# A change to a kernel

A Trainium2 kernel in Tile. Each change is traced through the code before it is run; then its result is given, and at the end why.

## The inputs

From the reference program:

~~~python
D_MODEL = 1024
BATCH = 1
SEQ = 512
DEPTH = 1
GRID_W = 64
D_MIX = 256
N_BRANCH = 4
EPS = 1e-6
HY_ORDER = 2
HY_SHORT = 3
HY_BANDS = 16
HY_EMB = 2 * HY_BANDS + 1
HY_FFN = 64
HY_TARGET = 1e-2
HY_FAST_DECAY = 0.3
HY_SLOW_DECAY = 1.5
FN_GROUPS = 4
MLA_HEADS = 4
MLA_NOPE = 64
MLA_ROPE = 32
MLA_V = 64
MLA_Q_RANK = 256
MLA_KV_RANK = 128
ROPE_THETA = 10000.0
Q_BLOCK = 128
NA_HEADS = 4
NA_HEAD_DIM = D_MIX // NA_HEADS
NA_WIN_R = 8
NA_WIN_C = 16
N_EXPERTS = 16
EC_CAPACITY_FACTOR = 2
D_FF_EXPERT = 1024
PLE_DIM = 256
HY_COLS = 3 * D_MIX
FN_COLS = D_MIX
NA_COLS = 3 * D_MIX
GATE_COLS = N_BRANCH * D_MODEL
IN_SIZES = (HY_COLS, FN_COLS, MLA_Q_RANK, MLA_KV_RANK, MLA_ROPE, NA_COLS, GATE_COLS)
IN_COLS = sum(IN_SIZES)
kernel_name = "hybrid_hyena_fnet_mla_natten_ec_moe_encoder"
~~~

The reference program's inputs, by name, type and shape:

~~~text
x: float32 [1, 512, 1024]
p: float32 [1, 1, 512, 256]
norm1_g: float32 [1, 1024]
w_in: float32 [1, 1024, 6304]
b_gate: float32 [1, 4096]
hy_conv_w: float32 [1, 3, 768]
hy_conv_b: float32 [1, 768]
hf_w1: float32 [1, 33, 64]
hf_b1: float32 [1, 64]
hf_freq: float32 [1, 2, 64]
hf_w2: float32 [1, 64, 64]
hf_b2: float32 [1, 64]
hf_w3: float32 [1, 64, 1024]
hy_skip: float32 [1, 2, 256]
q_norm_g: float32 [1, 256]
w_uq: float32 [1, 256, 384]
kv_norm_g: float32 [1, 128]
w_ukv: float32 [1, 128, 512]
rpb: float32 [1, 4, 15, 31]
w_br: float32 [1, 4, 256, 1024]
w_out: float32 [1, 1024, 1024]
norm2_g: float32 [1, 1024]
w_router: float32 [1, 1024, 16]
w_e_gate: float32 [1, 16, 1024, 1024]
w_e_up: float32 [1, 16, 1024, 1024]
w_e_down: float32 [1, 16, 1024, 1024]
norm3_g: float32 [1, 1024]
w_ple_gate: float32 [1, 1024, 1024]
w_ple_proj: float32 [1, 256, 1024]
final_g: float32 [1024]
~~~

## The kernel

This version passes the check below. Parts that the changes do not touch are left out, as marked.

~~~python
import math
from contextlib import ExitStack, contextmanager, nullcontext
import numpy as np
import concourse.bass as bass
from concourse import mybir
F32 = mybir.dt.float32
F32R = mybir.dt.float32r
I32 = mybir.dt.int32
U32 = mybir.dt.uint32
AF = mybir.ActivationFunctionType
ALU = mybir.AluOpType
AX = mybir.AxisListType
PSUM = bass.MemoryType.PSUM
DRAM = bass.MemoryType.DRAM
D = 1024
T = 512
R, C = 8, 64
EPS = 1e-6
NEG = -1.0e30
TWO_PI_1 = 6.28125
TWO_PI_2 = float(np.float32(2 * math.pi - 6.28125))
TWO_PI_3 = float(np.float32(2 * math.pi - 6.28125 - float(np.float32(2 * math.pi - 6.28125))))
MAGIC = 12582912.0
PI_CLAMP = 3.1415925
TP = np.arange(T)
NAT = (TP % R) * C + TP // R
PAR = np.array([r * C + 2 * c2 + par for par in range(2) for c2 in range(32) for r in range(8)])
BIG = 10
HEAP = 26
MB = 11
NP = 14
LP = 100
FN = (2, 4)
XW = (0, 3)
SQP = (0, 1, 2, 4, 6)
PW = (2, 3)
KS = 4
WARM = 3
SOLO = (14, 15)
NEARLY = 8
SM = {}
def _smalls_layout():
    off = 0
    for name, n in (("g1", 8), ("bg", 32), ("cw0", 6), ("cw1", 6), ("cw2", 6), ("cb", 6), ("sk", 4), ("qg", 2),
                    ("kg", 1), ("g3", 8), ("g2", 8), ("fr0", 1), ("fr1", 1), ("fb1", 1), ("fb2", 1)):
        SM[name] = (off, n)
        off += n
    return off
NSM = _smalls_layout()
def shape_constants():
# ... lines 51 to 74 left out
    c["c_rope"] = np.stack([np.tile(co, (4, 1)), np.tile(si, (4, 1))], axis=1)
# ... lines 76 to 88 left out
    masks = []
    for typ, c0, k0, nk in ((0, 0, 0, 24), (1, 16, 8, 32), (2, 48, 40, 24)):
        cq = c0 + cl
        cs = np.clip(cq - 8, 0, 48)
        ck = k0 + np.arange(nk)
        ok = (ck[None, :] >= cs[:, None]) & (ck[None, :] < cs[:, None] + 16)
        masks.append(np.repeat(np.where(ok, 0.0, NEG), 8, axis=1))
# ... lines 96 to 98 left out
    c["c_nat"] = np.tile(NAT[None, :], (128, 1))
    return {k: np.ascontiguousarray(v, dtype=np.float32) for k, v in c.items()}
def layouts(inp):
# ... lines 102 to 132 left out
    def put(name, v):
        off, n = SM[name]
        v = np.asarray(v).reshape(n, -1).T
        sm[:v.shape[0], off:off + n] = v
# ... lines 137 to 154 left out
    o["g2b"] = a["norm2_g"]
    o["gfb"] = a["final_g"][None]
    o["p"] = a["p"][0, 0]
    o["w_router"] = a["w_router"][0].reshape(8, 128, 16).transpose(1, 0, 2)
# ... lines 159 to 167 left out
def in_order(tc, nc, mark, engine):
    last, on = None, False
    for i in list(nc.cur_bb.bb.instructions):
        if on and i.engine == engine:
            if last is not None:
                tc.add_manual_dep(i, last.name, mybir.DependencyInfo(
                    mybir.DependencyClass.NoSync, mybir.DependencyReason.DATA), reason="in order")
            last = i
        on = on or i is mark
def body(tc, nc, A, out):
    with ExitStack() as ctx:
        _body(ctx, tc, nc, A, out)
def _body(ctx, tc, nc, A, out):
    act, dve, pool, pe, sp = nc.scalar, nc.vector, nc.gpsimd, nc.tensor, nc.sync
    p0 = ctx.enter_context(tc.tile_pool(name="p0", bufs=1))
    dram = ctx.enter_context(tc.tile_pool(name="dram", bufs=1, space=DRAM))
    psum = ctx.enter_context(tc.tile_pool(name="psum", bufs=1, space=PSUM))
    NBANK = {"mm": 2, "pj": 1, "y": 1, "b": 2, "t": 2}
    def ps(tag):
        return psum.tile([128, 512], F32, name=f"ps_{tag}", tag=tag, bufs=NBANK[tag])
    sm = p0.tile([128, NSM], F32, name="sm")
    act.dma_start(sm, A["sm"])
    ident = p0.tile([128, 128], F32, name="ident")
    ones = p0.tile([128, 1], F32, name="ones")
    dve.memset(ones, 1.0)
    rfil = p0.tile([128, 4], F32, name="rfil")
    tiny = ctx.enter_context(tc.tile_pool(name="tiny", bufs=1))
    rbs = p0.tile([128, 512], F32, name="rbs")
    def S(name, i=0):
        o, n = SM[name]
        return sm[:, o + i:o + i + 1]
    act.activation(rfil[:, 0:1], ones, AF.Sin, scale=ones)
    dve.memset(rbs, 0.0)
    warm = ps("y")
    for i in range(WARM):
        pe.matmul(warm, rbs[:, 0:128], rbs, start=True, stop=True)
    hbg = p0.tile([128, 32], F32, name="hbg")
    dve.tensor_scalar(hbg, sm[:, SM["bg"][0]:SM["bg"][0] + 32], 0.5, None, op0=ALU.mult)
    def small(n, tag, dt=F32, bufs=8):
        return tiny.tile([128, 16], dt, name=tag, tag=tag, bufs=bufs)[:, :n]
    def rows(ap, b):
        return bass.AP(tensor=ap.tensor, offset=ap.offset + b * 16 * D, ap=[[D, 16], [C * D, 8], [1, D]])
    def rstd(v, scale, out=None, tag="r"):
        n = v.shape[1]
        ve = small(n, tag + "v", bufs=2)
        dve.tensor_scalar(ve, v, scale, EPS, op0=ALU.mult, op1=ALU.add)
        i = small(n, tag + "i", I32, bufs=2)
        dve.tensor_scalar(i, ve.bitcast(I32), 1, None, op0=ALU.arith_shift_right)
# ... lines 216 to 230 left out
    def row_bcast(r, tag="b"):
        p = ps(tag)
        for b in range(4):
            pe.matmul(p[:, b * 128:(b + 1) * 128], r[:, b:b + 1].to_broadcast([128, 128]), ident,
                      start=True, stop=True)
        return p
    ring = ctx.enter_context(tc.tile_pool(name="ring", bufs=6))
    mpool = ctx.enter_context(tc.tile_pool(name="mp", bufs=1))
    def MT(name, dt=F32):
        return mpool.tile([128, 512], dt, name=name, tag="m", bufs=MB)
    def YT(name, dt=F32R):
        return mpool.tile([128, 512], dt, name=name, tag="y", bufs=8)
    ctxL = ctx.enter_context(ExitStack())
    ctxR = ctx.enter_context(ExitStack())
    hpool = ctxL.enter_context(tc.tile_pool(name="hT", bufs=1))
    wsp = ctxL.enter_context(tc.tile_pool(name="wsplit", bufs=2))
    gp = ctxL.enter_context(tc.tile_pool(name="gp", bufs=1))
    rb = ctxL.enter_context(tc.tile_pool(name="rb", bufs=4))
    ctxB = ctxR.enter_context(ExitStack())
    pin = ctxB.enter_context(tc.tile_pool(name="pin", bufs=8, side="right"))
    heap = ctxB.enter_context(tc.tile_pool(name="heap", bufs=HEAP, side="right"))
    def H(name, dt=F32):
        return heap.tile([128, 512], dt, name=name, tag="h")
    def PIN(name):
        return pin.tile([128, 512], F32, name=name, tag="p")
    def U_():
        return gp.tile([128, 528], F32, name="U", tag="U", bufs=2)
    wq = {}
    def wload(key, src):
        t = ring.tile([128, 1024], F32, name="w", tag="w")
        sp.dma_start(t, src)
        wq[key] = t
    def wsplit(key):
        raw = wq.pop(key)
        hi = wsp.tile([128, 1024], F32R, name="whi", tag="whi")
        act.copy(hi, raw)
        lo = wsp.tile([128, 1024], F32R, name="wlo", tag="wlo")
        (pool if key in PW else dve).tensor_sub(lo, raw, hi.bitcast(F32))
        return hi, lo
    def split(name, v, alloc=H, eng=dve):
        n, w = v.shape
        hi = (YT if name == "ht" else alloc)(name + "h", F32R)[0:n, 0:w]
        lo = (YT if name == "P" else MT if name == "M" else alloc)(name + "l", F32R)[0:n, 0:w]
        act.copy(hi, v)
        eng.tensor_sub(lo, v, hi.bitcast(F32))
        return hi, lo
    def mms(p, w, ws, m, ms, start, stop):
        mm3(p, w[0][:, ws], w[1][:, ws], m[0][:, ms], m[1][:, ms], start, stop)
# ... lines 279 to 284 left out
    hhi = [hpool.tile([128, 512], F32R, name=f"hhi{k}") for k in range(8)]
    hlo = [hpool.tile([128, 512], F32R, name=f"hlo{k}") for k in range(8)]
    xt_ = []
    for i in range(4):
        t = ring.tile([128, 1024], F32, name="w", tag="w")
# ... lines 290 to 294 left out
    for k in range(8):
        x = xt_[k // 2][:, (k % 2) * 512:(k % 2 + 1) * 512]
        act.activation(hhi[k], x, AF.Copy, scale=S("g1", k))
        dve.scalar_tensor_tensor(hlo[k], x, S("g1", k), hhi[k].bitcast(F32), op0=ALU.mult, op1=ALU.subtract)
        if k == 1:
# ... lines 300 to 302 left out
    for k in range(8):
        x = xt_[k // 2][:, (k % 2) * 512:(k % 2 + 1) * 512]
        s2 = H("sq")
        if k in SQP:
            pool.tensor_mul(s2, x, x)
        else:
            act.activation(s2, x, AF.Square)
# ... lines 310 to 317 left out
    for i in range(4):
        t = YT("win", F32)
        sp.dma_start(t, A["c_win"][:, i])
        win.append(t)
# ... lines 322 to 333 left out
    def sin_layer(p, fr, fb):
        a = H("sa")[0:64]
        dve.tensor_scalar(a, p, S(fb)[0:64], S(fr)[0:64], op0=ALU.add, op1=ALU.mult)
        k = H("sk")[0:64]
        dve.tensor_scalar(k, a, 1.0 / (2 * math.pi), MAGIC, op0=ALU.mult, op1=ALU.add)
        dve.tensor_scalar(k, k, MAGIC, None, op0=ALU.subtract)
        for c in (TWO_PI_1, TWO_PI_2, TWO_PI_3):
            dve.scalar_tensor_tensor(a, k, -c, a, op0=ALU.mult, op1=ALU.add)
        dve.tensor_scalar(a, a, PI_CLAMP, -PI_CLAMP, op0=ALU.min, op1=ALU.max)
        act.activation(a, a, AF.Sin)
        return a
    def mm3(p, whi, wlo, mhi, mlo, start, stop):
        pe.matmul(p, whi, mhi, start=start, stop=False)
        pe.matmul(p, whi, mlo, start=False, stop=False)
        pe.matmul(p, wlo, mhi, start=False, stop=stop)
    def proj(whi, wlo, tag="mm"):
        p = ps(tag)
        for k in range(8):
            s = slice(k * 128, (k + 1) * 128)
            mm3(p, whi[:, s], wlo[:, s], hhi[k], hlo[k], k == 0, k == 7)
        return p
    def proj_in(m, dst, view=None):
        p = proj(*(w01[m] if m < 2 else wsplit(m)), "pj" if m == 2 else "mm")
        if view is None:
            dve.tensor_mul(dst, p, rbs)
        else:
            dve.tensor_mul(view(dst), p.rearrange("p (c a r) -> p a c r", a=2, r=8),
                           rbs.rearrange("p (c a r) -> p a c r", a=2, r=8))
    UC = []
    for m in range(6):
        U = U_()
# ... lines 365 to 369 left out
        t1 = H("c1")
        act.activation(t1, U[:, 8:520], AF.Identity, bias=S("cb", m), scale=S("cw1", m))
        dve.scalar_tensor_tensor(t1, U[:, 0:512], S("cw0", m), t1, op0=ALU.mult, op1=ALU.add)
        uc = H("uc")
# ... lines 374 to 391 left out
    for i in range(4):
# ... lines 393 to 399 left out
        P_, M_, Q_ = H("P"), H("M"), H("Q")
        for o in range(2):
# ... lines 402 to 404 left out
            act.activation(fb[o], fb[o], AF.Square)
            pool.tensor_add(Q_[:, s], fb[o][:, 0:256], fb[o][:, 256:512])
        if i:
            pool.tensor_add(Q_, Q_, Qs)
        Qs = Q_
        Pt.append(split("P", P_, eng=dve))
# ... lines 411 to 414 left out
    KR, KI = [], []
    for fc in range(2):
        fs = slice(fc * 128, (fc + 1) * 128)
        fi = slice(256 + fc * 128, 256 + (fc + 1) * 128)
        for src, sl, dst in ((Pt, fs, KR), (Mt, fi, KI)):
            pr = []
            for par in (1, 0):
# ... lines 422 to 424 left out
                if par:
                    od = H("od")
                    act.copy(od, p)
            kk = [MT("K0"), MT("K1")]
            dve.tensor_add(kk[0], p, od)
            dve.tensor_sub(kk[1], p, od)
# ... lines 431 to 439 left out
    def long_conv(z, o):
# ... lines 441 to 483 left out
        for c in range(2):
# ... lines 485 to 493 left out
            t = H("cv")
            act.activation(t, p, AF.Identity, bias=0.0, scale=rfil[:, o * 2 + c:o * 2 + c + 1])
            dve.scalar_tensor_tensor(t, z[c], S("sk", o * 2 + c), t, op0=ALU.mult, op1=ALU.add)
            res.append(t)
        return res
    Y = {}
    @contextmanager
    def later(n):
        c = tc.cur_priority
        tc.cur_priority = c + n
        yield
        if n:
            tc.cur_priority = c
    def put_y(n, c, t):
        hi = YT("yh")
        act.copy(hi, t)
        lo = YT("yl")
        dve.tensor_sub(lo, t, hi.bitcast(F32))
        Y[n, c] = hi, lo
# ... lines 513 to 526 left out
    M = [MT(f"M{d}") for d in range(8)]
    first = [True] * 8
    def gates(n):
        wbr = []
        for d in range(8):
            wload(("g", n, d), A["w_in"][18 + n * 8 + d])
            t = rb.tile([128, 256], F32, name="wb", tag="wb")
            sp.dma_start(t, A["w_br"][n * 8 + d])
            wbr.append(t)
        for d in range(8):
            bh = rb.tile([128, 256], F32R, name="bh", tag="bh", bufs=2)
            act.copy(bh, wbr[d])
            bl = rb.tile([128, 256], F32R, name="bl", tag="bl", bufs=2)
            dve.tensor_sub(bl, wbr[d], bh.bitcast(F32))
            p = proj(*wsplit(("g", n, d)))
            g = gp.tile([128, 512], F32, name="sg", tag="sg", bufs=3)
            dve.tensor_mul(g, p, rbs)
            act.activation(g, g, AF.Tanh, bias=hbg[:, n * 8 + d:n * 8 + d + 1], scale=0.5)
            q = ps("pj")
            for c in range(2):
                s = slice(c * 128, (c + 1) * 128)
# ... lines 548 to 562 left out
    BM = {}
    for typ, (m0, nk, mt, mo) in enumerate(((64, 192, 0, 0), (0, 256, 0, 192), (0, 192, 1, 0))):
        for pair in range(2):
            t = H("BM")
            for hh in range(2):
                pool.tensor_add(t[:, hh * nk:(hh + 1) * nk], rpb[pair][:, hh * 256 + m0:hh * 256 + m0 + nk],
                                mk[mt][:, mo:mo + nk])
            BM[typ, pair] = t
# ... lines 571 to 591 left out
    KB = ((0, 24, 0), (8, 32, 1), (24, 32, 1), (40, 24, 2))
    PIECES = (((0, 64, 0, 0), (64, 192, 1, 0)), ((0, 128, 1, 0), (128, 256, 2, 0)),
              ((0, 128, 2, 0), (128, 256, 3, 0)), ((0, 128, 3, 0), (128, 192, 0, 64)))
    for pair in range(2):
        py = ps("y")
        for b in range(4):
            k0, nkc, typ = KB[b]
            nk = nkc * 8
            if b % 2 == 0:
# ... lines 601 to 710 left out
    V = [H("V0"), H("V1")]
# ... lines 712 to 718 left out
    for pair in range(2):
        PT = {}
        for hh in range(2):
# ... lines 722 to 724 left out
            for b in range(4):
# ... lines 726 to 732 left out
                sm_ = small(1, "msm", bufs=4)
                act.activation(t, p, AF.Exp, bias=nm, scale=sc, accum_out=sm_)
                ri = small(1, "mri", bufs=4)
                dve.reciprocal(ri, sm_)
# ... lines 737 to 800 left out
    xr = ctx.enter_context(tc.tile_pool(name="xr", bufs=1, side="right", reuse_waits="tile"))
    X = [xr.tile([128, D], F32, name=f"X{b}") for b in range(4)]
    nat = xr.tile([128, T], F32, name="nat")
    ia = xr.tile([128, 32], F32, name="ia")
    iap = xr.tile([128, 8], F32, name="iap")
    iai = xr.tile([128, 8], I32, name="iai")
    wr = xr.tile([128, 8, 16], F32, name="wr")
    wo = ctxR.enter_context(tc.tile_pool(name="wo", bufs=8, side="right", reuse_waits="tile"))
    def load_out(half):
        r_ = []
        for kp in range(4):
            wload("o", A["w_out"][half * 4 + kp])
            raw = wq.pop("o")
            for kk in range(2):
                r = raw[:, kk * 512:(kk + 1) * 512]
                hi = wo.tile([128, 512], F32R, name="woh", tag="woh")
                act.copy(hi, r)
                lo = wo.tile([128, 512], F32R, name="wol", tag="wol")
                dve.tensor_sub(lo, r, hi.bitcast(F32))
                r_.append((hi, lo))
        return r_
    gates(2)
    gates(1)
    for b in range(4):
        sp.dma_start(X[b], rows(A["x"], b))
    wout = [load_out(0)]
    ctxL.close()
    xl = ctx.enter_context(tc.tile_pool(name="xl", bufs=1, reuse_waits="tile"))
    def XH(name, dt=F32):
        return xl.tile([128, 512], dt, name=name, tag="x", bufs=8)
    xT = [[XH("xT"), XH("xT")] for b in range(4)]
    xe = xl.tile([128, D], F32, name="xe")
    grow = xl.tile([128, D], F32, name="grow")
    same = xl.tile([128, 64], F32, name="same")
    one = xl.tile([128, 128], F32, name="one")
    e6 = [xl.tile([128, 64], F32, name=f"e6{i}") for i in range(2)]
    WG = [xl.tile([128, D], F32, name=f"WG{k}") for k in range(8)]
    zp = ctx.enter_context(tc.tile_pool(name="zp", bufs=5, reuse_waits="tile"))
    h2d = dram.tile([T, D], F32, name="h2d")
    def ZT(name):
        return zp.tile([128, D], F32, name=name, tag="z")
    pT = ZT("pT")
    wpp = [ZT("wpp") for k in range(2)]
    def bcast_row(t, ap):
        act.dma_start(t, bass.AP(tensor=ap.tensor, offset=ap.offset, ap=[[0, 128], [1, D]]))
    MG = []
    for d in range(8):
        hi = YT(f"Mh{d}")
        act.activation(hi, M[d], AF.Copy, scale=0.5)
        lo = MT("Ml", F32R)
        dve.scalar_tensor_tensor(lo, M[d], 0.5, hi.bitcast(F32), op0=ALU.mult, op1=ALU.subtract)
        MG.append((hi, lo))
    wout.append(load_out(1))
    act.dma_start(wr, A["w_router"])
    act.dma_start(pT, A["pT"].rearrange("p k t -> p (k t)"))
    for k in range(2):
        act.dma_start(wpp[k], A["w_ple_proj"][k])
    for k in range(8):
        dve.tensor_scalar(wr[:, k, :], wr[:, k, :], S("g2", k), None, op0=ALU.mult)
    bcast_row(grow, A["g2b"])
    act.dma_start(nat, A["c_nat"])
    act.dma_start(one, A["c_rev"])
    lgw = [xl.tile([128, 64], F32, name=f"lgw{i}") for i in range(2)]
    for i in range(2):
        dve.memset(lgw[i], 0.0)
    ss = small(8, "ss", bufs=1)
    r2 = small(4, "r2", bufs=1)
    lgp = ps("y")
    aTp = ps("pj")
    def sumsq(t, acc, junk):
        act.activation(junk, t, AF.Square, accum_out=acc)
    for half in range(2):
        s = slice(half * 512, (half + 1) * 512)
        for b in range(4):
            p = ps("mm")
            t = slice(b * 128, (b + 1) * 128)
            for k in range(8):
                mh, ml = MG[k]
                wh, wl = wout[half][k]
                pe.matmul(p, mh[:, t], wh, start=k == 0, stop=False)
                pe.matmul(p, mh[:, t], wl, start=False, stop=False)
                pe.matmul(p, ml[:, t], wh, start=False, stop=k == 7)
            dve.tensor_add(X[b][:, s], X[b][:, s], p)
            p = ps("t")
            for k in range(4):
                pe.transpose(p[:, k * 128:(k + 1) * 128], X[b][:, half * 512 + k * 128:half * 512 + (k + 1) * 128],
                             ident)
            act.copy(xT[b][half], p)
            sumsq(X[b][:, s], ss[:, half * 4 + b:half * 4 + b + 1], xe[:, (b % 2) * 512:(b % 2 + 1) * 512])
            if half == 1:
                for k in range(8):
                    pe.matmul(lgp[:, b * 16:(b + 1) * 16], xT[b][k // 4][:, (k % 4) * 128:(k % 4 + 1) * 128],
                              wr[:, k, :], start=k == 0, stop=k == 7)
                l_ = lgp[:, b * 16:(b + 1) * 16]
                mx = small(1, "rmx", bufs=2)
                dve.reduce_max(mx, l_, axis=AX.X)
                sb = small(1, "sb", bufs=2)
                dve.tensor_add(sb, ss[:, b:b + 1], ss[:, 4 + b:5 + b])
                r = r2[:, b:b + 1]
                rstd(sb, 1.0 / D, out=r)
                dve.tensor_scalar(mx, mx, r, -1.0, op0=ALU.mult, op1=ALU.mult)
                lg = small(16, "lg", bufs=2)
                sm_ = small(1, "rsm", bufs=2)
                act.activation(lg, l_, AF.Exp, bias=mx, scale=r, accum_out=sm_)
                ri = small(1, "rri", bufs=2)
                dve.reciprocal(ri, sm_)
                lw = lgw[b % 2]
                for h in range(2):
                    last = dve.tensor_scalar(lw[:, h * 32:h * 32 + 16], lg, ri, None, op0=ALU.mult)
                pe.transpose(aTp[0:64, b * 128:(b + 1) * 128], lw, ident)
    ctxR.close()
    big = ctx.enter_context(tc.tile_pool(name="big", bufs=BIG, side="right", reuse_waits="tile"))
    aT = xe[0:64, 0:256]
    for h, copy in ((0, act.copy), (1, dve.tensor_copy)):
        hs = slice(h * 32, (h + 1) * 32)
        copy(aT[hs].rearrange("p (r c) -> p c r", r=4),
             aTp[hs].rearrange("p (c r) -> p c r", r=8)[:, :, 4 * h:4 * h + 4])
    vals = xe[0:64, 256:384]
    idx = xe[0:64, 384:448].bitcast(U32)
    aT = [aT, xe[0:64, 736:992]]
    for i in range(8):
        s = slice(8 * i, 8 * i + 8)
        v, w = aT[i % 2], aT[(i + 1) % 2]
        dve.max(vals[:, s], v)
        if i < 7:
            dve.match_replace(out=w, in_to_replace=vals[:, s], in_values=v, imm_value=-1.0)
        dve.max_index(idx[:, s], vals[:, s], v)
    idf = xe[0:64, 448:576]
    twice = [idx[r].rearrange("p (i k) -> p i k", i=1).to_broadcast([32, 2, 64]) for r in (slice(0, 32), slice(32, 64))]
    dve.tensor_copy(idf[0:32].rearrange("p (i k) -> p i k", i=2), twice[0])
    dve.tensor_scalar(idf[32:64].rearrange("p (i k) -> p i k", i=2), twice[1], 256.0, None, op0=ALU.add)
    dve.tensor_copy(vals[:, 64:128], vals[:, 0:64])
    p = ps("t")
    pe.transpose(p[:, 0:64], idf, ident[0:64, 0:64])
    pe.transpose(p[:, 64:128], vals, ident[0:64, 0:64])
    tk = xe[:, 576:704]
    act.copy(tk, p[:, 0:128])
    tv = tk.rearrange("p (a h e) -> p a h e", a=2, h=2)[:, :, :, 0:16]
    p = ps("t")
    pv = p[:, 0:32].rearrange("p (a e) -> p a e", a=2)
    merge = pe.matmul(pv, one, tv[:, :, 1, :], start=True, stop=True)
    m = xe[:, 704:720]
    dve.tensor_tensor(m, tv[:, 1, 0], pv[:, 1], op=ALU.is_ge)
    dve.tensor_tensor(ia[:, 16:32], tv[:, 1, 0], pv[:, 1], op=ALU.max)
    d = xe[:, 720:736]
    dve.tensor_sub(d, tv[:, 0, 0], pv[:, 0])
    dve.tensor_mul(d, d, m)
    for par in range(2):
        r = slice(par * 64, (par + 1) * 64)
        dve.tensor_add(iai[r], d[r].rearrange("p (a b) -> p a b", b=2)[:, :, par],
                       pv[r, 0].rearrange("p (a b) -> p a b", b=2)[:, :, par])
    dve.tensor_add(ia[:, 0:16], d, pv[:, 0])
    for par in range(2):
        r = slice(par * 64, (par + 1) * 64)
        cast = dve.tensor_copy(iap[r], ia[r, 0:16].rearrange("p (a b) -> p a b", b=2)[:, :, par])
    for b in range(4):
        h2 = ZT("h2")
        with tc.issue_after(last.ins) if b == 3 else nullcontext():
            dve.scalar_tensor_tensor(h2, X[b], r2[:, b:b + 1], grow, op0=ALU.mult, op1=ALU.mult)
        act.dma_start(rows(h2d[:], b), h2)
    dst = [small(1, f"dst{i}", bufs=1) for i in range(2)]
    dsti = [small(1, f"dsti{i}", I32, bufs=1) for i in range(2)]
    for i, e in enumerate(SOLO):
        dve.tensor_scalar(dst[i], ia[:, e:e + 1], 2.0, None, op0=ALU.mult)
        dve.tensor_scalar(dst[i][64:128], dst[i][64:128], 1.0, None, op0=ALU.add)
        dve.tensor_copy(dsti[i], dst[i])
    for k in range(8):
        sp.dma_start(WG[k], A["w_ple_gate"][k])
        act.activation(WG[k], WG[k], AF.Copy, scale=S("g3", k))
    def parts(hi, lo, v, eng=dve):
        act.copy(hi, v)
        eng.tensor_sub(lo, v, hi.bitcast(F32))
    def xparts(b):
        r_ = []
        for i in range(2):
            p = ps("t")
            for k in range(4):
                pe.transpose(p[:, k * 128:(k + 1) * 128], X[b][:, (4 * i + k) * 128:(4 * i + k + 1) * 128], ident)
            r_.append((MT("xTh", F32R), YT("xTl")))
            parts(*r_[i], p)
        return r_
    nsplit = 0
    def gsplit(k, h, eng=dve):
        nonlocal nsplit
        if nsplit < 2:
            gh_.append((MT if nsplit else XH)("gh", F32R))
            gl_.append((MT if nsplit else XH)("gl", F32R))
        hi, lo = gh_[nsplit % 2], gl_[nsplit % 2]
        nsplit += 1
        parts(hi, lo, WG[k][:, h * 512:(h + 1) * 512], eng)
        return hi, lo
    xps, Z = [], []
    def base(i):
        bp, h = divmod(i, 2)
        if h == 0:
            for j in range(2):
                xps.append(xparts(2 * bp + j))
                Z.append(ZT("Z"))
        p = [ps("b"), ps("b")]
        for k in range(8):
            gh, gl = gsplit(k, h, (dve, pool)[k % 2])
            for j in range(2):
                hi, lo = xps[2 * bp + j][k // 4]
                t = slice((k % 4) * 128, (k % 4 + 1) * 128)
                mm3(p[j], hi[:, t], lo[:, t], gh, gl, k == 0, k == 7)
        for j in range(2):
            act.copy(Z[2 * bp + j][:, h * 512:(h + 1) * 512], p[j])
    gh_, gl_ = [], []
    n_w = 0
    def wtile(src):
        nonlocal n_w
        n_w += 1
        if n_w % (BIG + 6) < 6:
            t = ring.tile([128, 1024], F32, name="w", tag="w")
        else:
            t = big.tile([128, 1024], F32, name="w2", tag="w2")
        sp.dma_start(t, src)
        return t
    ys = [MT("ys"), MT("ys")]
    sg = XH("sg")
    hd = XH("hd").rearrange("p (a b c) -> p a b c", a=4, b=2)
    def fetch(j):
        return pool.indirect_dma_start(out=xe, out_offset=None, in_=h2d[:],
                                       in_offset=bass.IndirectOffsetOnAxis(ap=iai[:, j:j + 1], axis=0))
    def turn(j):
        r_ = []
        for i in range(2):
            p = ps("t")
            for k in range(4):
                c = slice((4 * i + k) * 128, (4 * i + k + 1) * 128)
                pe.transpose(p[:, k * 128:(k + 1) * 128], xe[:, c], ident)
            t = XH("xt")
            act.copy(t, p)
            r_.append(t)
        return r_
    def halves(t):
        return [t[:, 0:512], t[:, 512:1024]]
    def early(k):
        if k < 2:
            return [XH("we"), XH("we")]
        if k < 4:
            return [YT("we", F32), YT("we", F32)]
        return [MT("we"), MT("we")]
    def up(e, xts):
        wg, wu, wd = [], [], []
        for k in range(8):
            s = slice(k * 128, (k + 1) * 128)
            wg.append(wtile(A["w_e_gate"][e, s, :]))
            wu.append(wtile(A["w_e_up"][e, s, :]))
        for k in range(8):
            if e == 0 and k < NEARLY:
                wd.append(early(k))
                for h in range(2):
                    sp.dma_start(wd[k][h], A["w_e_down"][e, k * 128:(k + 1) * 128, h * 512:(h + 1) * 512])
            else:
                wd.append(halves(wtile(A["w_e_down"][e, k * 128:(k + 1) * 128, :])))
        g, u = ps("mm"), ps("mm")
        for k in range(8):
            for t, w in ((g, wg), (u, wu)):
                for h in range(2):
                    pe.matmul(t[h * 64:(h + 1) * 64], xts[k // 4][:, (k % 4) * 128 + (e % 2) * 64:(k % 4) * 128 + (e % 2 + 1) * 64], w[k][:, h * 512:(h + 1) * 512],
                              start=k == 0, stop=k == 7)
        act.activation(sg, g, AF.Silu)
        dve.tensor_mul(sg, sg, u)
        return wd
    def paired(y, lt, w, k0=0, k1=8, order=range(8)):
        for n, k in list(enumerate(order))[k0:k1]:
            for h in range(2):
                pe.matmul(y[h * 64:(h + 1) * 64], lt[:, k % 4, k // 4, :], w[k][h],
                          start=n == 0, stop=n == 7)
    def hidden():
        p = ps("t")
        for k in range(4):
            pe.transpose(p[:, k * 128:(k + 1) * 128], sg[:, k * 128:(k + 1) * 128], ident)
        act.copy(hd.rearrange("p a b c -> p (a b c)"), p)
    def down(e, wd):
        y = ps("y")
        paired(y, hd, wd)
        if e >= NP:
            return y
        r = slice((e % 2) * 64, (e % 2 + 1) * 64)
        for h in range(2):
            hs = slice(h * 64, (h + 1) * 64)
            act.activation(ys[h][r], y[hs], AF.Copy, scale=ia[hs, 16 + e:17 + e])
    def scatter(s_, hi, lo, add):
        for b in range(4):
            for h in range(2):
                p = ps("b")
                t = s_[:, b * 128:(b + 1) * 128]
                pe.matmul(p, t, hi[h], start=True, stop=False)
                pe.matmul(p, t, lo[h], start=False, stop=True)
                s = slice(h * 512, (h + 1) * 512)
                dve.tensor_add(add[b][:, s], add[b][:, s], p)
    def spread(j):
        sel = MT("sel", F32R)
        dve.tensor_scalar(sel, nat, iap[:, j:j + 1], None, op0=ALU.is_equal)
        yh, yl = [[MT("yh", F32R) for h in range(2)] for i in range(2)]
        for h in range(2):
            parts(yh[h], yl[h], ys[h])
        scatter(sel, yh, yl, X)
    def half(t, q, h):
        if h:
            dve.tensor_scalar(t, q, 0.5, None, op0=ALU.mult)
        else:
            act.activation(t, q, AF.Copy, scale=0.5)
    def project(blocks):
        for b in blocks:
            for h in range(2):
                q = ps(("pj", "y")[h])
                for k in range(2):
                    pe.matmul(q, pT[:, k * 512 + b * 128:k * 512 + (b + 1) * 128],
                              wpp[k][:, h * 512:(h + 1) * 512], start=k == 0, stop=k == 1)
                half(pp[b][h], q, 0)
    def project_rows():
        pg = MT("pg")
        pool.indirect_dma_start(out=pg[:, 0:256], out_offset=None, in_=A["p"],
                                in_offset=bass.IndirectOffsetOnAxis(ap=iai[:, 7:8], axis=0))
        p = ps("t")
        for k in range(2):
            pe.transpose(p[:, k * 128:(k + 1) * 128], pg[:, k * 128:(k + 1) * 128], ident)
        act.copy(pg[:, 256:512], p[:, 0:256])
        for i in range(2):
            q = ps("b")
            for k in range(2):
                t = slice(256 + k * 128 + i * 64, 256 + k * 128 + (i + 1) * 64)
                for h in range(2):
                    pe.matmul(q[h * 64:(h + 1) * 64], pg[:, t], wpp[k][:, h * 512:(h + 1) * 512],
                              start=k == 0, stop=k == 1)
            half(ppg[i], q, i)
    def embed():
        for i in range(2):
            r = slice(i * 64, (i + 1) * 64)
            with tc.issue_after(cast.ins):
                for j in range(2):
                    dve.tensor_copy(one[r, j * 64:(j + 1) * 64], ident[r, r])
        p = ps("t")
        for i, e in enumerate(SOLO):
            v = p[:, i * 64:(i + 1) * 64]
            pe.matmul(v, ia[0:64, e:e + 1].to_broadcast([64, 128]), ident[0:64, 0:64], start=True, stop=True)
            dve.tensor_scalar(e6[i], v, iap[:, 6:7], None, op0=ALU.is_equal)
        dve.tensor_scalar(same, p[:, 64:128], ia[:, 14:15], None, op0=ALU.is_equal)
    def gather():
        s1, sT = MT("s1"), MT("sT", F32R)
        dve.tensor_scalar(s1, nat, iap[:, 7:8], None, op0=ALU.is_equal)
        p = ps("t")
        for b in range(4):
            pe.transpose(p[:, b * 128:(b + 1) * 128], s1[:, b * 128:(b + 1) * 128], ident)
        act.copy(sT, p)
        q = [ps("b"), ps("b")]
        for b in range(4):
            t = sT[:, b * 128:(b + 1) * 128]
            for h in range(2):
                hi, lo = MT("xh", F32R), MT("xl", F32R)
                parts(hi, lo, X[b][:, h * 512:(h + 1) * 512])
                pe.matmul(q[h], t, hi, start=b == 0, stop=False)
                pe.matmul(q[h], t, lo, start=False, stop=b == 3)
        for i in range(2):
            for h in range(2):
                (dve.tensor_copy if h else act.copy)(xg[i][h * 64:(h + 1) * 64], q[h][i * 64:(i + 1) * 64])
    def spread_rows(m, y, t):
        q = ps("b")
        for h in range(2):
            pe.matmul(q[h * 64:(h + 1) * 64], m[h], y[h], start=True, stop=True)
        dve.tensor_add(t, t, q)
    def row_rstd(v, tag, junk):
        a = small(2, tag + "a", bufs=2)
        q = ps("t")
        for i in range(2):
            s = slice(i * 256, (i + 1) * 256)
            sumsq(v[:, s], a[:, i:i + 1], junk[:, s])
            pe.matmul(q[:, 0:1], one, a[:, i:i + 1], start=i == 0, stop=i == 1)
        return rstd(q[:, 0:1], 1.0 / D, tag=tag)
    def finish_start(x_, xgT, junk):
        for i in range(2):
            p = ps("t")
            s = slice(i * 256, (i + 1) * 256)
            for k in range(2 * i, 2 * i + 2):
                pe.transpose(p[:, k * 128:(k + 1) * 128], x_[:, k * 128:(k + 1) * 128], ident)
            act.copy(xgT[:, s], p[:, s])
        r = row_rstd(x_, "u", junk)
        dve.tensor_scalar(r, r, 0.5, None, op0=ALU.mult)
        return r
    def finish_gate(c, xgT, k0, k1):
        paired(c, xgT.rearrange("p (a b c) -> p a b c", a=4, b=2), [halves(w) for w in WG], k0, k1,
               (0, 4, 1, 5, 2, 6, 3, 7))
    def finish_end(i, x_, c, r, zg, junk):
        for s in (slice(0, 256), slice(256, 512)):
            act.activation(zg[:, s], c[:, s], AF.Tanh, scale=r)
            dve.scalar_tensor_tensor(zg[:, s], zg[:, s], 1.0, ppg[i][:, s], op0=ALU.add, op1=ALU.mult)
            dve.tensor_add(x_[:, s], x_[:, s], zg[:, s])
        r = row_rstd(x_, "w", junk)
        dve.tensor_mul(x_, x_, fin)
        dve.tensor_scalar(x_, x_, r, None, op0=ALU.mult)
    pp = [[YT("PP", F32) for i in range(2)] for b in range(2)] + [halves(grow), halves(ZT("pp3"))]
    with later(LP):
        project((0, 2))
    with later(LP), tc.issue_after(merge.ins):
        project((1, 3))
    g = fetch(0)
    xts = turn(0)
    mark = nc.cur_bb.bb.instructions[-1]
    for e in range(NP):
        wd = up(e, xts)
        if e % 2 == 0 and e:
            spread(e // 2 - 1)
        if e == 1:
            ppg = [rbs, MT("ppg")]
            project_rows()
        if e == 10:
            with tc.issue_after(g.ins):
                embed()
        if e == 12:
            xg = [MT("xg") for i in range(2)]
            gather()
        hidden()
        if e % 2:
            nxt = turn(e // 2 + 1)
        else:
            g = fetch(e // 2 + 1)
        down(e, wd)
        if e % 2:
            xts = nxt
    wd = up(14, xts)
    spread(6)
    for i in range(2):
        spread_rows([e6[i], e6[i]], ys, xg[i])
    hidden()
    y = down(14, wd)
    for i in range(4):
        base(i)
    fin = YT("fin", F32)
    for h in range(2):
        hs = slice(h * 64, (h + 1) * 64)
        pool.dma_start(fin[hs], bass.AP(tensor=A["gfb"].tensor, offset=A["gfb"].offset + h * 512, ap=[[0, 64], [1, 512]]))
    gfb = [YT("gfb", F32) for h in range(2)]
    for h in range(2):
        pool.dma_start(gfb[h], bass.AP(tensor=A["gfb"].tensor, offset=A["gfb"].offset + h * 512, ap=[[0, 128], [1, 512]]))
    y14, xgT = xe[:, 0:512], xe[:, 512:1024]
    act.activation(y14, y, AF.Copy, scale=ia[:, 30:31])
    dve.tensor_add(xg[0], xg[0], y14)
    spread_rows([same[0:64], same[64:128]], [y14[0:64], y14[64:128]], xg[1])
    r14 = finish_start(xg[0], xgT, y14)
    c14 = ps("pj")
    wd = up(15, xts)
    finish_gate(c14, xgT, 0, KS)
    hidden()
    y = down(15, wd)
    finish_gate(c14, xgT, KS, 8)
    xgT2, zg2 = MT("xgT"), MT("zg")
    for i in range(2):
        s = slice(i * 256, (i + 1) * 256)
        last = dve.scalar_tensor_tensor(xg[1][:, s], y[:, s], ia[:, 31:32], xg[1][:, s], op0=ALU.mult, op1=ALU.add)
    r15 = finish_start(xg[1], xgT2, zg2)
    c15 = ps("mm")
    with tc.issue_after(last.ins):
        finish_end(0, xg[0], c14, r14, y14, xgT)
    finish_gate(c15, xgT2, 0, 8)
    finish_end(1, xg[1], c15, r15, zg2, xgT2)
    in_order(tc, nc, mark, pe.engine)
    s3 = small(8, "s3", bufs=1)
    for b in range(4):
        for h in range(2):
            s = slice(h * 512, (h + 1) * 512)
            sumsq(X[b][:, s], s3[:, b * 2 + h:b * 2 + h + 1], nat)
    s3b = small(4, "s3b", bufs=1)
    dve.reduce_sum(s3b, s3.rearrange("p (b h) -> p b h", h=2), axis=AX.X)
    r3 = small(4, "r3", bufs=1)
    dve.tensor_scalar(r3, rstd(s3b, 1.0 / D), 0.5, None, op0=ALU.mult)
    for b in range(4):
        s4 = small(2, "s4", bufs=2)
        for h in range(2):
            s = slice(h * 512, (h + 1) * 512)
            z = Z[b][:, s]
            act.activation(z, z, AF.Tanh, scale=r3[:, b:b + 1])
            dve.scalar_tensor_tensor(z, z, 1.0, pp[b][h], op0=ALU.add, op1=ALU.mult)
            dve.tensor_add(X[b][:, s], X[b][:, s], z)
            sumsq(X[b][:, s], s4[:, h:h + 1], nat)
        s4b = small(1, "s4b", bufs=2)
        dve.tensor_add(s4b, s4[:, 0:1], s4[:, 1:2])
        r4 = rstd(s4b, 1.0 / D)
        for h in range(2):
            s = slice(h * 512, (h + 1) * 512)
            dve.scalar_tensor_tensor(X[b][:, s], X[b][:, s], r4, gfb[h], op0=ALU.mult, op1=ALU.mult)
        sp.dma_start(rows(out, b), X[b])
    for i in range(2):
        pool.indirect_dma_start(out=out.rearrange("t (h d) -> (t h) d", h=2),
                                out_offset=bass.IndirectOffsetOnAxis(ap=dsti[i], axis=0), in_=xg[i], in_offset=None)
_OUT = "out_0_dram"
def kernel(**inputs):
    import concourse.bacc as _bacc
    import concourse.tile as _tile
    from concourse.bass_utils import run_bass_kernel_spmd as _run
    nc = _bacc.Bacc("TRN2", target_bir_lowering=False, num_devices=1)
    arrays, aps = {}, {}
    for name, v in layouts(inputs).items():
        key = f"in_{name}_dram"
        arrays[key] = v
        aps[name] = nc.dram_tensor(key, v.shape, mybir.dt.from_np(v.dtype), kind="ExternalInput").ap()
    out = nc.dram_tensor(_OUT, (T, D), F32, kind="ExternalOutput").ap()
    with _tile.TileContext(nc) as tc:
        body(tc, nc, aps, out)
    r = _run(nc, [arrays], core_ids=[0])
    return r.results[0][_OUT].reshape(1, T, D)
~~~

## The check

Each version is built for the chip and then run in the instruction-level simulator with its race detector on. The run must end, and the outputs must be finite and agree with the reference within bounds. A version can fail by a data race, a semaphore race, a deadlock, NaN or inf, wrong values, a read of memory that it has not written, or a refusal by the build. The simulator fills memory that was never written with NaN and refuses most reads of bytes that still belong to an earlier tile. Tile gives a tile its slot at its first write; tiles of one tag take their slots in the order in which the code first writes them, while other ready work may be reordered; a deadlock over slots is found when the kernel is built. The race detector takes semaphore waits and drains, with what follows from them, as order. Queue order serves between TensorE's matmuls and transposes, except in the row-tile case below; on another engine it does not order a compute instruction's write after an earlier compute instruction's read, whatever the distance. It also counts as data races, when nothing orders them, two engines on one PSUM bank and 32-partition quadrant, reads included; two matmuls from different row tiles of one tiling mode into one bank and quadrant; and two Pool instructions in which different Q7 cores both read or both write the same 16 partitions, the cores being counted from each operand's start partition. A wait on an engine's compute instruction covers its earlier compute instructions. Most reads of SBUF or PSUM bytes last written under another tensor's name are refused, padding included.

## Change 1, to the kernel above

~~~diff
--- before.py
+++ after.py
@@ -998,7 +998,7 @@
                 Z.append(ZT("Z"))
         p = [ps("b"), ps("b")]
         for k in range(8):
-            gh, gl = gsplit(k, h, (dve, pool)[k % 2])
+            gh, gl = gsplit(k, h)
             for j in range(2):
                 hi, lo = xps[2 * bp + j][k // 4]
                 t = slice((k % 4) * 128, (k % 4 + 1) * 128)
@@ -1041,7 +1041,7 @@
         if k < 4:
             return [YT("we", F32), YT("we", F32)]
         return [MT("we"), MT("we")]
-    def up(e, xts):
+    def load(e):
         wg, wu, wd = [], [], []
         for k in range(8):
             s = slice(k * 128, (k + 1) * 128)
@@ -1054,14 +1054,21 @@
                     sp.dma_start(wd[k][h], A["w_e_down"][e, k * 128:(k + 1) * 128, h * 512:(h + 1) * 512])
             else:
                 wd.append(halves(wtile(A["w_e_down"][e, k * 128:(k + 1) * 128, :])))
-        g, u = ps("mm"), ps("mm")
-        for k in range(8):
-            for t, w in ((g, wg), (u, wu)):
+        return wg, wu, wd
+    def up_part(e, xts, w2, acc, k0, k1):
+        for k in range(k0, k1):
+            x = xts[k // 4][:, (k % 4) * 128 + (e % 2) * 64:(k % 4) * 128 + (e % 2 + 1) * 64]
+            for t, w in zip(acc, w2):
                 for h in range(2):
-                    pe.matmul(t[h * 64:(h + 1) * 64], xts[k // 4][:, (k % 4) * 128 + (e % 2) * 64:(k % 4) * 128 + (e % 2 + 1) * 64], w[k][:, h * 512:(h + 1) * 512],
-                              start=k == 0, stop=k == 7)
-        act.activation(sg, g, AF.Silu)
-        dve.tensor_mul(sg, sg, u)
+                    pe.matmul(t[h * 64:(h + 1) * 64], x, w[k][:, h * 512:(h + 1) * 512], start=k == 0, stop=k == 7)
+    def gated(acc):
+        act.activation(sg, acc[0], AF.Silu)
+        dve.tensor_mul(sg, sg, acc[1])
+    def up(e, xts):
+        wg, wu, wd = load(e)
+        acc = ps("mm"), ps("mm")
+        up_part(e, xts, (wg, wu), acc, 0, 8)
+        gated(acc)
         return wd
     def paired(y, lt, w, k0=0, k1=8, order=range(8)):
         for n, k in list(enumerate(order))[k0:k1]:
@@ -1220,37 +1227,42 @@
         down(e, wd)
         if e % 2:
             xts = nxt
-    wd = up(14, xts)
+    wg, wu, wd = load(14)
+    acc = ps("mm"), ps("mm")
+    up_part(14, xts, (wg, wu), acc, 0, 2)
     spread(6)
     for i in range(2):
         spread_rows([e6[i], e6[i]], ys, xg[i])
+    up_part(14, xts, (wg, wu), acc, 2, 8)
+    gated(acc)
+    base(0)
     hidden()
     y = down(14, wd)
-    for i in range(4):
-        base(i)
-    fin = YT("fin", F32)
+    y14, xgT = xe[:, 0:512], xe[:, 512:1024]
+    act.activation(y14, y, AF.Copy, scale=ia[:, 30:31])
+    dve.tensor_add(xg[0], xg[0], y14)
+    fin = MT("fin")
     for h in range(2):
         hs = slice(h * 64, (h + 1) * 64)
         pool.dma_start(fin[hs], bass.AP(tensor=A["gfb"].tensor, offset=A["gfb"].offset + h * 512, ap=[[0, 64], [1, 512]]))
-    gfb = [YT("gfb", F32) for h in range(2)]
+    gfb = [XH("gfb") for h in range(2)]
     for h in range(2):
         pool.dma_start(gfb[h], bass.AP(tensor=A["gfb"].tensor, offset=A["gfb"].offset + h * 512, ap=[[0, 128], [1, 512]]))
-    y14, xgT = xe[:, 0:512], xe[:, 512:1024]
-    act.activation(y14, y, AF.Copy, scale=ia[:, 30:31])
-    dve.tensor_add(xg[0], xg[0], y14)
+    base(1)
     spread_rows([same[0:64], same[64:128]], [y14[0:64], y14[64:128]], xg[1])
     r14 = finish_start(xg[0], xgT, y14)
-    c14 = ps("pj")
     wd = up(15, xts)
-    finish_gate(c14, xgT, 0, KS)
+    base(2)
     hidden()
     y = down(15, wd)
-    finish_gate(c14, xgT, KS, 8)
     xgT2, zg2 = MT("xgT"), MT("zg")
     for i in range(2):
         s = slice(i * 256, (i + 1) * 256)
         last = dve.scalar_tensor_tensor(xg[1][:, s], y[:, s], ia[:, 31:32], xg[1][:, s], op0=ALU.mult, op1=ALU.add)
+    c14 = ps("pj")
+    finish_gate(c14, xgT, 0, 8)
     r15 = finish_start(xg[1], xgT2, zg2)
+    base(3)
     c15 = ps("mm")
     with tc.issue_after(last.ins):
         finish_end(0, xg[0], c14, r14, y14, xgT)
~~~

### Trace

1. The hunks in order.
- `gsplit(k, h)` loses its engine argument, so every `tensor_sub` for the `gl` halves runs on `dve`. Same tiles (tags "x" and "m").
- `up` is split into `load`, `up_part` and `gated`. Weight tiles come from tags "w"/"w2", the accumulators from two "mm" banks, and the result goes to `sg`.
- Expert 14: k 0..1 run before `spread(6)` and `spread_rows`, k 2..7 after them, then `gated`, `base(0)`, `hidden`, `down`.
- `fin` changes from YT (tag "y", 8 slots) to MT (tag "m", 11). `gfb` changes from YT to XH (tag "x", 8). All three are created earlier.
- `base(1)` comes after the `gfb` loads, `base(2)` after `up(15, xts)`, and `base(3)` after `finish_start(xg[1], xgT2, zg2)`.
- `c14 = ps("pj")` moves behind `down(15)`, and its gate runs in one call over 0..8.

2. Engine hunk. Is `dve.tensor_sub(lo, v, hi.bitcast(F32))` legal? `v` is a slice of `WG[k]` in SBUF, `hi` and `lo` are SBUF tiles, and all start at partition 0. It has two SBUF inputs in one quadrant, so the hang rule of the Trainium skill's VectorE page (two SBUF inputs in different quadrants) is not met. Closed by the signature `eng=dve`.

3. Split of `up`. For k=0, `start=k == 0` opens both groups, and `start` is false for k=2..7. The open groups sit in the two "mm" banks. Between the parts, `spread(6)` and `spread_rows` use `ps("b")` only. Could another `first_mm` clear the bits of an "mm" bank? The Trainium skill's PSUM page limits the zero region to the output's own bank and its written quadrants, and tiles of tag "b" are in other banks. The "mm" pair is next requested in `up(15)`, after `gated(acc)`. Closed.

4. `sg` and `hd`. `gated` writes `sg`, `base(0)` does not touch it, and `hidden()` reads it. Expert 15 overwrites it after `hidden` of 14. `y14` lies in `xe`, which was last read by `turn(7)` at e=13. Tile orders these accesses. Closed.

5. Tag "y", 8 slots. `pp[0]` and `pp[1]` hold 4 to the end. `base(0)` makes two `xTl` for each of two blocks, 4 more, giving 8. `base(1)` reuses them. `base(2)` makes 4 new ones after `base(1)` has released the old. `fin` and `gfb` no longer ask here. The count reaches 8 and no more.

6. Tag "x", 8 slots. At the `gfb` loads the live tiles are `sg`, `hd`, the two `xt` of `turn(7)` (needed by `up(15)`), and the XH `gh` and `gl` of `nsplit == 0` (needed to `base(3)`), which makes 6. With two `gfb` it is 8. No later XH is made. It just fits.

7. Tag "m", 11 slots. How many are held over the tail? Going by first writes in code order:
- `ppg[1] = MT("ppg")`: written in `project_rows`, read in `finish_end(1, ...)`. 1.
- `xg`: two tiles, read by the final indirect DMAs. 3.
- `ys` (2): last read by the `spread_rows([e6[i], e6[i]], ys, xg[i])` calls, since `down(14)` returns at `if e >= NP: return y`. Freed then.
- `spread(6)` takes `sel`, two `yh` and two `yl`: 5 + 3 + 2 = 10. Fits, and all of it is freed afterwards.
- `base(0)`: `xparts(0)` and `xparts(1)` give 4 `xTh`. At `nsplit == 1` one MT `gh` and one MT `gl` follow: 3 + 4 + 2 = 9.
- `fin = MT("fin")`: 10. It is read by `dve.tensor_mul(x_, x_, fin)` in both `finish_end` calls.
- `base(1)`: no new ones. `base(2)`: the 4 old `xTh` are released after `base(1)`'s matmuls and 4 new ones for blocks 2 and 3 are written. Still 10.

8. Now `finish_start(xg[1], xgT2, zg2)`, placed before `base(3)`. Its first `act.copy(xgT[:, s], p[:, s])` gives `xgT2` its slot: 11. Then `row_rstd(x_, "u", junk)` calls `sumsq(v[:, s], a[:, i:i + 1], junk[:, s])`, whose ACT instruction is the first write of `zg2`: the twelfth tile, for 11 slots.

9. Can any of the 11 be released without `zg2`? Each one's last accessor:
- `xTh` ×4: `base(3)`, as `xps[2 * bp + j][k // 4]` with bp=1 and h=1 reads both halves of blocks 2 and 3.
- MT `gh` and `gl`: rewritten and read in `base(3)` for k=1, 3, 5, 7.
- `fin` and `ppg[1]`: `finish_end(1, ...)`, which takes `r15`, the result of this very `finish_start`.
- `xg[0]` and `xg[1]`: the scatter at the end.
- `xgT2`: `finish_gate(c15, xgT2, 0, 8)` and then the junk of `finish_end(1, ...)`.
The `finish_end` group depends on `r15`, hence on `zg2`. Only `base(3)` has no data dependence on `zg2`.

10. Could the scheduler run `base(3)` first, so that its six tiles are freed before `zg2` is written? `in_order(tc, nc, mark, pe.engine)` is called after `finish_end(1, ...)`. It chains every TensorE instruction from `mark` on with `add_manual_dep`, in traced order. Inside `row_rstd`, `pe.matmul(q[:, 0:1], one, a[:, i:i + 1], ...)` is traced before any `base(3)` matmul, and it reads `a`, which is the `accum_out` of the ACT instruction that writes `zg2`. The chain is: `zg2` write waits for a slot; the slot waits for `base(3)` matmuls; these wait behind the `row_rstd` matmul; that one waits for `a`; `a` comes from the `zg2` write. A closed cycle, on every schedule.

11. Recheck of the count against the old order. There `base(3)` stood before `xgT2` and `zg2` were first written, so `xTh` ×4, `gh` and `gl` were already free, and `fin` was in tag "y". The old tail held 3 + 2 = 5. The limit `MB = 11` is thus consistent with the earlier version, and the new total of 12 comes from the moved `base(3)` together with the moved `fin`.

12. Remaining places. In the first `finish_start(xg[0], xgT, y14)` the junk is `y14` in `xe`, with no slot needed; `spread_rows` has already read `y14`. `c14` in "pj" has no rival, as `project` is long done. `c15 = ps("mm")` follows `gated` of expert 15. `base(3)` uses both "b" banks after the earlier `spread_rows`. Nothing further is found.

13. Weighing. Tags "x" and "y" fit exactly and the PSUM groups stay intact. Tag "m" needs a twelfth slot at the `zg2` write while every possible release lies behind it through the forced TensorE order. This is certain rather than schedule-dependent, and it would be met when slots are assigned, before simulation. The forecast is a deadlock found by the build.

Verdict before the run: it deadlocks (chance of passing: 3 in 100).

### Result

The version deadlocked.

~~~text
DeadlockException: Deadlock detected!
Tile zg_7387 (needed by I-7417, InstActivation from kernel.py::871) is waiting for a slot of tag 'm' of pool 'mp' (bufs=11); all of that tag's slots are held by fin_7065, gh_6980, gl_6981, ppg_4999, xTh_7262, xTh_7271, xTh_7281, xTh_7290, xgT_7386, xg_6580, xg_6581.
If the tiles on a line above must be live at the same time, raise bufs= for their tag or give some of them another tag.
  line 1312, in kernel: with _tile.TileContext(nc) as tc:
~~~

## Trying a fix

Steps 7 to 10 found this: `zg_7387`, needed by activation I-7417, is the twelfth tile for `bufs=11`; the eleven named holders match their list. `zg2` needs 512 columns outside tag "m", and `sg` is idle after `hidden()` of expert 15.

~~~diff
--- before.py
+++ after.py
@@ -1256,5 +1256,5 @@
     hidden()
     y = down(15, wd)
-    xgT2, zg2 = MT("xgT"), MT("zg")
+    xgT2, zg2 = MT("xgT"), sg
     for i in range(2):
         s = slice(i * 256, (i + 1) * 256)
~~~

Tag "m" now peaks at eleven with `xgT2`, and `sg` already owns an "x" slot, so no tag grows. The junk write waits only for the expert 15 transposes of `sg`, which precede `base(3)` in the forced order, so the cycle opens. Shape and dtype match, and nothing reads `sg` as hidden values afterwards. The risk left is a fault in the moved tail that the deadlock hid; the recount of tags "x", "y" and "z" shows none. Chance of passing: 88 in 100.

The patched version passed the check.

The pass confirms that the cycle is open and that the moved tail runs clean in the simulator; the version was not run on a chip. The forecast's "waits only for" is false: the junk write also needs the `scalar_tensor_tensor` results in `xg[1]`. These already need `hidden()` through `hd`, so the patch adds no order there. It cures the fault and gives up no part of the change. `hd`, idle after `down(15, wd)`, could serve too, but only flattened by `hd.rearrange("p a b c -> p (a b c)")`, as it is a 4-D view; that was not run.

## Why change 1 failed

A tile's first write waits for a free slot of its tag, so when all slots are held, at least one holder's release must not lie behind an instruction that needs that write. The rule comes from Tile's slot assignment; here the order that `in_order(tc, nc, mark, pe.engine)` forces puts `base(3)` behind such an instruction. Before the change, `base(3)` was traced ahead of both tail tiles and `fin` was in tag "y", so the tail held 5 slots of "m".

On a chip. The build stops while the instructions are being ordered, so no program exists and nothing reaches a chip.

The trace in hindsight. The forecast of the trace was right. Steps 8 and 10 decided it.

Step 9 says "Only `base(3)` has no data dependence on `zg2`". That is false. `finish_end(0, ...)` uses `r14` and `c14`, so the release of `xg[0]` does not depend on `zg2` through data either. One thing that blocks it is the `row_rstd` matmul inside `finish_end(0, ...)`, traced after `base(3)` and held by the same `in_order` chain. The conclusion stands.

Step 1 says that the weight tiles come from tags "w"/"w2". That is false for expert 0, whose down weights come from `early(k)`, under tags "x", "y" and "m". The count of the tail does not change.

The pass of the patched version supports the count that "x" and "y" fit.

To carry over. When work is moved past the first write of a tile under a forced TensorE order, count the tag's live tiles at that write. Then check, for every holder, whether its release sits behind an instruction that needs the blocked write, through data or through the order chain. The build deadlocks if all slots are held and every release does; one free release is enough for one tile.
